# Start-up and PE-stream rework: first x block fetched together with its scale, shorter PE warm-up, unrolled value-projection steps, earlier waits before the spatial-gate matmuls

A Trainium2 kernel in raw Bass, reviewed for correctness before it was run.

## The reference

~~~python
import jax, jax.numpy as jnp
from jax import lax
import numpy as np
D_MODEL = 2048
BATCH = 1
SEQ = 256
DEPTH = 1
DEC_BATCH = 8
DEC_SEQ = 8
PAST_LEN = 2048
PAGE_SIZE = 128
E_A = D_MODEL // 2
HA = 4
DA = E_A // HA
CHUNK = 128
HB = 4
E_B = D_MODEL // 2
DV = E_B // HB
DK = DV // 2
K_B = HB * DK
GATE_RANK = 16
GATE_TAU = 16.0
GLA_CHUNK = 16
PLE_DIM = 256
EPS = 1e-6
SPLIT_SIZES = (E_A, E_A, E_A, K_B, K_B, E_B, E_B, GATE_RANK, D_MODEL, D_MODEL)
N_IN = sum(SPLIT_SIZES)
kernel_name = "hybrid_gmlp_gla_gated_merge_step"
def rms_norm(x, g):
    xf = x.astype(jnp.float32)
    y = xf * lax.rsqrt(jnp.mean(xf * xf, axis=-1, keepdims=True) + EPS)
    return (y * g.astype(jnp.float32)).astype(x.dtype)
def split_cols(t):
    outs, off = [], 0
    for s in SPLIT_SIZES:
        outs.append(t[..., off:off + s])
        off += s
    return outs
def chunk_spatial_gate(u, v, w_s, b_s):
    B, L, _ = v.shape
    n_c = -(-L // CHUNK)
    pad = n_c * CHUNK - L
    vp = jnp.pad(v, ((0, 0), (0, pad), (0, 0))).reshape(B, n_c, CHUNK, HA, DA)
    mask = jnp.tril(jnp.ones((CHUNK, CHUNK), dtype=bool))
    w = jnp.where(mask[None], w_s, jnp.zeros((), w_s.dtype))
    s = jnp.einsum('gts,bcsgd->bctgd', w, vp) + b_s.T[None, None, :, :, None]
    s = s.reshape(B, n_c * CHUNK, E_A)[:, :L]
    return u * s
def gla(q, k, v, log_a, s0):
    B, L = q.shape[:2]
    n_c = -(-L // GLA_CHUNK)
    pad = n_c * GLA_CHUNK - L
    def blocks(t):
        t = jnp.pad(t, ((0, 0), (0, pad), (0, 0), (0, 0)))
        return t.reshape(B, n_c, GLA_CHUNK, HB, t.shape[-1]).transpose(1, 0, 3, 2, 4)
    qc, kc, vc, ac = blocks(q), blocks(k), blocks(v), blocks(log_a)
    mask = jnp.tril(jnp.ones((GLA_CHUNK, GLA_CHUNK), dtype=bool))
    def step(S, inp):
        qb, kb, vb, ab = inp
        qb = qb.astype(jnp.float32)
        kb = kb.astype(jnp.float32)
        vb = vb.astype(jnp.float32)
        b = jnp.cumsum(ab.astype(jnp.float32), axis=-2)
        q_t = qb * jnp.exp(b)
        k_t = kb * jnp.exp(-b)
        att = jnp.where(mask, jnp.einsum('bhtd,bhsd->bhts', q_t, k_t), 0.0)
        o = jnp.einsum('bhts,bhsv->bhtv', att, vb) + jnp.einsum('bhtd,bhdv->bhtv', q_t, S)
        b_last = b[..., -1:, :]
        k_d = kb * jnp.exp(b_last - b)
        S = jnp.exp(b_last[..., 0, :])[..., None] * S + jnp.einsum('bhsd,bhsv->bhdv', k_d, vb)
        return S, o
    S, o = lax.scan(step, s0.astype(jnp.float32), (qc, kc, vc, ac))
    o = o.transpose(1, 0, 3, 2, 4).reshape(B, n_c * GLA_CHUNK, HB, DV)[:, :L]
    return o.astype(v.dtype), S.astype(s0.dtype)
def layer(x, p, s0, g_pre, w_in, g_v, w_s, b_s, w_a2, b_a, g_o, w_pa, w_pb, w_o, g_post, w_pg, w_pe):
    B, L, _ = x.shape
    xn = rms_norm(x, g_pre)
    u_a, v_a, z_a, q_b, k_b, v_b, z_b, a_lr, m_a, m_b = split_cols(xn @ w_in)
    v_a = rms_norm(v_a, g_v)
    y_a = chunk_spatial_gate(u_a, v_a, w_s, b_s) * jax.nn.silu(z_a)
    log_a = jax.nn.log_sigmoid((a_lr @ w_a2 + b_a).astype(jnp.float32)) / GATE_TAU
    q = q_b.reshape(B, L, HB, DK) * (DK ** -0.5)
    k = k_b.reshape(B, L, HB, DK)
    v = v_b.reshape(B, L, HB, DV)
    o, s_new = gla(q, k, v, log_a.reshape(B, L, HB, DK), s0)
    y_b = rms_norm(o, g_o).reshape(B, L, E_B) * jax.nn.silu(z_b)
    m = jax.nn.sigmoid(m_a) * (y_a @ w_pa) + jax.nn.sigmoid(m_b) * (y_b @ w_pb)
    h = x + rms_norm(m @ w_o, g_post)
    h = h + jax.nn.sigmoid(h @ w_pg) * (p @ w_pe)
    return h, s_new, v_a
def setup_inputs(seed: int = 0) -> dict:
    key = jax.random.key(seed)
    ks = jax.random.split(key, 20)
    f32 = jnp.float32
    nrm = lambda k, shape, scale: jax.random.normal(k, shape, f32) * scale
    return {
        "x_prompt": nrm(ks[0], (BATCH, SEQ, D_MODEL), 1.0),
        "x_sample": nrm(ks[1], (DEC_BATCH, DEC_SEQ, D_MODEL), 1.0),
        "p_prompt": nrm(ks[2], (DEPTH, BATCH, SEQ, PLE_DIM), 1.0),
        "p_sample": nrm(ks[3], (DEPTH, DEC_BATCH, DEC_SEQ, PLE_DIM), 1.0),
        "state_gla": nrm(ks[4], (DEPTH, DEC_BATCH, HB, DK, DV), 0.5),
        "g_pre": 1.0 + nrm(ks[5], (DEPTH, D_MODEL), 0.05),
        "w_in": nrm(ks[6], (DEPTH, D_MODEL, N_IN), D_MODEL ** -0.5),
        "g_v": 1.0 + nrm(ks[7], (DEPTH, E_A), 0.05),
        "w_s": nrm(ks[8], (DEPTH, HA, CHUNK, CHUNK), CHUNK ** -0.5),
        "b_s": 1.0 + nrm(ks[9], (DEPTH, HA, CHUNK), 0.1),
        "w_a2": nrm(ks[10], (DEPTH, GATE_RANK, K_B), GATE_RANK ** -0.5),
        "b_a": nrm(ks[11], (DEPTH, K_B), 0.1),
        "g_o": 1.0 + nrm(ks[12], (DEPTH, HB, DV), 0.05),
        "w_pa": nrm(ks[13], (DEPTH, E_A, D_MODEL), E_A ** -0.5),
        "w_pb": nrm(ks[14], (DEPTH, E_B, D_MODEL), E_B ** -0.5),
        "w_o": nrm(ks[15], (DEPTH, D_MODEL, D_MODEL), D_MODEL ** -0.5),
        "g_post": 1.0 + nrm(ks[16], (DEPTH, D_MODEL), 0.05),
        "w_pg": nrm(ks[17], (DEPTH, D_MODEL, D_MODEL), D_MODEL ** -0.5),
        "w_pe": nrm(ks[18], (DEPTH, PLE_DIM, D_MODEL), PLE_DIM ** -0.5),
    }
def reference(x_prompt, x_sample, p_prompt, p_sample, state_gla, g_pre, w_in, g_v, w_s, b_s,
              w_a2, b_a, g_o, w_pa, w_pb, w_o, g_post, w_pg, w_pe):
    hp, hs = x_prompt, x_sample
    sp_list, ss_list, cv_list = [], [], []
    for i in range(DEPTH):
        wts = (g_pre[i], w_in[i], g_v[i], w_s[i], b_s[i], w_a2[i], b_a[i], g_o[i],
               w_pa[i], w_pb[i], w_o[i], g_post[i], w_pg[i], w_pe[i])
        s0_prompt = jnp.zeros((hp.shape[0], HB, DK, DV), hp.dtype)
        hp, s_p, _ = layer(hp, p_prompt[i], s0_prompt, *wts)
        hs, s_s, v_s = layer(hs, p_sample[i], state_gla[i], *wts)
        sp_list.append(s_p)
        ss_list.append(s_s)
        cv_list.append(v_s)
    state_gla_prompt = jnp.stack(sp_list)
    state_gla_sample = jnp.stack(ss_list)
    chunk_v_sample = jnp.stack(cv_list)
    return (hp, hs, state_gla_prompt, state_gla_sample, chunk_v_sample)
_drawn_inputs = setup_inputs
def setup_inputs(seed=0):
    import zlib
    import numpy as np
    out = dict(_drawn_inputs(seed))
    spreads = {}
    factors = {}
    for name, (base, spread) in spreads.items():
        noise = np.random.default_rng([zlib.crc32(name.encode()), seed]).standard_normal(out[name].shape)
        drawn = base * np.exp(spread * noise) if base else spread * noise
        out[name] = __import__('jax').numpy.asarray(drawn.astype(out[name].dtype))
    for name, factor in factors.items():
        out[name] = (out[name] * factor).astype(out[name].dtype)
    return out
~~~

## The kernel before

This version passed the check below.

Parts that the change does not touch are left out, as marked.

~~~python
from contextlib import ExitStack, contextmanager
import concourse.bass as bass
import numpy as np
from concourse import mybir
F32, F32R, I32 = mybir.dt.float32, mybir.dt.float32r, mybir.dt.int32
ACT = mybir.ActivationFunctionType
ALU = mybir.AluOpType
P = 128
D = 2048
SEQ, CHUNK = 256, 128
DEC_B, DEC_L = 8, 8
DEC = DEC_B * DEC_L
T = SEQ + DEC
EA = EB = D // 2
HA, HB = 4, 4
WAVE = 4
DV, DK = EB // HB, EB // HB // 2
RANK, TAU, EPS = 16, 16.0, 1e-6
PLE = 256
KX = D // P
KE = EA // P
UK = 8
BLK = 32
NBLK = SEQ // BLK
MID = BLK // 2 - 1
GRP = BLK // DEC_L
S_K = 0
S_Q = S_K + HB
S_V = S_Q + HB
S_ZB = S_V + KE
S_VA = S_ZB + KE
S_ZA = S_VA + KE
S_U = S_ZA + KE
S_GATE = S_U + KE
S_WO = S_GATE + 3 * KX
S_PE = S_WO + KX
S_PG = S_PE + 2
STEPS = S_PG + KX
UNITS = 2 * STEPS
C_GPRE, C_GV, C_GO, C_BA, C_GPOST, C_PARAMS = 0, KX, KX + KE, KX + 2 * KE, KX + 2 * KE + HB, 2 * KX + 2 * KE + HB
C_ID, C_ONE, C_ATT, C_ATS, C_RESET = 0, P, 2 * P, 3 * P, 3 * P + DEC
C_LOWER = C_RESET + T
C_CONSTS = C_LOWER + 1
# ... lines 44 to 55 left out
@contextmanager
def repeat(eng, n, per):
    starts = {t: t.value for t in per}
    with eng.Fori(0, n) as i:
# ... lines 60 to 66 left out
def build(nc, A, O):
    ctx = ExitStack()
    with ctx:
        XC = 8
        XB = KX // XC
        def sem(name):
            return ctx.enter_context(nc.semaphore(name))
        KB = 1024
        start = -(-nc.sbuf_base // 64) * 64
        SMALL = 19 * KB + 256 + 512 + 32
        total = 188 * KB + SMALL
        ctx.enter_context(nc.sbuf_tensor("arena", [P, (total + start - nc.sbuf_base + 3) // 4 + 1], F32))
# ... lines 79 to 82 left out
        TB = T * 4
# ... lines 84 to 118 left out
        o_sb = at("o", M0 + 2 * slot, [P, KE, T])
        q_x = at("q_among_zeros", M0 + 7 * slot, [P, HB, DEC_B, BLK])
        oq = at("o_old_states", M0 + 5 * slot + 2 * TB, [P, DEC_B // GRP, DV])
        za_gate = at("za_gate", M0, [P, KE, T])
        va_t = at("va_tokens", Y0 + 28 * KB, [P, 2, EA])
# ... lines 124 to 132 left out
        mlo = at("m_lo", M0 + 20 * KB, [P, KX, T], F32R)
        vx_t = at("v_stacked_rows", Y0, [P, DEC_B, DV], F32R)
        kx_t = at("k_stacked_rows", Y0 + 8 * KB, [P, DEC_B, DK], F32R)
        v_ts = at("v_tokens_dec", Y0 + 12 * KB, [DEC, EB])
        att_s = at("att_dec", Y0 + 16 * KB, [DEC, HB, DEC])
# ... lines 138 to 140 left out
        v_lo = at("v_tokens_lo", Y0 + 20 * KB, [P, 2, EB], F32R)
        ak = at("att_and_kd", Y0 + 28 * KB, [P, 2, HB, SEQ + DK])
        ak_hi_0 = at("att_and_kd_hi_0", M0, [P, HB, SEQ + DK], F32R)
        ak_hi_1 = [at(f"att_and_kd_hi_1{n}", o, [P, HB // 2, P + DK], F32R) for n, o in enumerate((Y0 + 18 * KB, M0 + 28 * KB))]
        AK_PARTS = ((0, 0, HB, ak_hi_0), (1, 0, HB // 2, ak_hi_1[0]), (1, HB // 2, HB, ak_hi_1[1]))
        ak_lo = at("att_and_kd_lo", Y0 + 28 * KB, [P, 2, HB, SEQ + DK], F32R)
        wr_raw = at("w_alr_raw", Y0 + 23 * KB, [P, KX, BLK])
        wr = at("w_alr_scaled", Y0 + 25 * KB, [P, KX, BLK])
        places = [at(f"state_dec{n}", o, [P, HB, DV]) for n, o in
                  enumerate((M0 + 4 * slot, M0, M0 + 4 * KB, Y0 + 17 * KB, Y0 + 24 * KB, M0 + 6 * slot))]
        s0 = [places[n] for n in (0, 1, 2, 4, 3, 5, 0, 4)]
        o_sq = at("o_sq", M0 + 8 * KB, [P, 2, SEQ])
        o_sum = at("o_sum", Y0 + 36 * KB, [P, HB, SEQ])
        yhi = [at(n, Y0 + o * KB, [P, KE, T], F32R) for n, o in (("ya_hi", 0), ("yb_hi", 20))]
        ylo = [at(n, Y0 + o * KB, [P, KE, T], F32R) for n, o in (("ya_lo", 10), ("yb_lo", 30))]
        h_sb = at("h", Y0, [P, KX, T])
        x_sb = at("x_sb", X0, [P, KX, T])
        v_sb = at("v_b", X0, [P, KE, T])
        va_sb = at("v_a", X0, [P, KE, T])
        sp_sb = at("spatial", X0, [P, KE, T])
        zb_gate = at("zb_gate", X0 + 10 * KB, [P, KE, T])
        mo_sb = at("mo", X0, [P, KX, T])
        off = C0
        small = {}
        for name, shape in (("params", [P, C_PARAMS]), ("consts", [P, C_CONSTS]), ("w_s_t", [P, HA, CHUNK]),
                            ("b_s_sb", [P, HA, CHUNK]), ("decays", [P, HB, 2 * NBLK + 8]),
                            ("r_tok", [P, T]), ("tmp", [P, 4, T]), ("sig", [P, 2, T]), ("warm", [P, 8])):
            if name == "tmp":
                last_parts = at("last_squares_parts", off + 2 * TB, [P, 2, T], F32R)
            small[name] = at(name, off, shape)
            off += -(-int(np.prod(shape[1:])) * 4 // 32) * 32
        ones_r = at("ones_r", off, [P, P], F32R)
        par, con, wst, bs = (small[n] for n in ("params", "consts", "w_s_t", "b_s_sb"))
        decays, r_tok, tmp, sig = (small[n] for n in ("decays", "r_tok", "tmp", "sig"))
        ident, ones = con[:, C_ID:C_ID + P], con[:, C_ONE:C_ONE + P]
        def col(c, i):
            return par[:, c + i:c + i + 1]
        def new_tokens(x):
            return x[:, :, SEQ:T].rearrange("p h (b t) -> p b h t", t=DEC_L)
        bank = [ctx.enter_context(nc.psum_tensor(f"bank{b}", [P, 512], F32)) for b in range(8)]
        VT_STEPS = {S_V + 5: (0, 4), S_V + 7: (4, 2), S_ZB: (6, 2), S_ZB + 2: (8, 8), S_ZB + 5: (16, 8), S_ZB + 6: (24, 8)}
        KT_STEPS = {S_ZB + 3: (0, 8), S_ZB + 4: (8, 8)}
        OP_BANKS = (0, 2, 3, 4, 5, 6, 7, 1)
        PE_BANKS = ((4, 5, 6, 7), (0, 1, 2, 3), (4, 5, 6, 7), (0, 1, 2, 3))
        VAT_STEPS = (0, 0, 0, 0, 4, 4, 4, 4, 0, 3, 5, 5, 3)
        R_VA, R_OS = 2 * DEC, 2 * DEC + 2
        OT_STEPS = {5: (0, 6), 6: (6, 4), 7: (10, 6)}
        D64, D128, DDEC = NBLK, NBLK + 4, NBLK + 5
        PG_BANKS = (4, 5, 6, 7)
        SP_BANKS = (2, 3, 5, 6, 7, 4, 2, 3)
        Q_BANKS = (6, 7, 0, 1)
        NORM_BANK = 3
        x_loaded = [sem(f"x_loaded{c}") for c in range(XC)]
        x_first, w_first = sem("x_first_loaded"), sem("w_first_loaded")
        x_third, w_third = sem("x_third_loaded"), sem("w_third_loaded")
        hi_half, lo_half = sem("w_half_hi"), sem("w_half_lo")
        par_loaded, consts_loaded, alrw_loaded = sem("par_loaded"), sem("consts_loaded"), sem("alrw_loaded")
        raw_loaded = [sem(f"raw_loaded{q}") for q in range(4)]
        hi_ready = sem("hi_ready")
# ... lines 200 to 230 left out
        q_zeroed, q_ready = sem("q_zeroed"), sem("q_among_zeros_ready")
        oq_done, oq_copied = sem("o_old_states_done"), sem("o_old_states_copied")
        kv_done, st_ready = sem("kv_done"), sem("st_ready")
        o_turned, os_squared = sem("o_turned"), sem("o_samples_squared")
        vs_split, o_summed = sem("va_squares_split"), sem("o_summed")
# ... lines 236 to 240 left out
        sp_done, sp_read = sem("sp_done"), sem("sp_read")
        s0_loaded = [sem(f"s0_loaded{b}") for b in range(DEC_B)]
        s0_stored = [sem(f"s0_stored{b}") for b in range(DEC_B)]
        st_stored, cv_stored = sem("st_stored"), sem("cv_stored")
        sig_done = sem("sig_done")
# ... lines 246 to 252 left out
        pe_read, last_kept, last_done = sem("pe_read"), sem("last_kept"), sem("last_done")
        sum_last, hn_ready, h_full, h_rounded, h_split = sem("sum_last"), sem("hn_ready"), sem("h_full"), sem("h_rounded"), sem("h_split")
        out_ready, out_stored = sem("out_ready"), sem("out_stored")
        dve_own, act_own, pool_own = sem("dve_own"), sem("act_own"), sem("pool_own")
        r_rows = nc.dram_tensor("r_rows", (HB, SEQ), F32, kind="Internal").ap()
        v_rows = nc.dram_tensor("v_rows", (DEC_B, 2, 2, DEC_L, EB), F32, kind="Internal").ap()
        k_rows = nc.dram_tensor("k_rows", (DEC_B, 2, 2, DEC_L, HB * DK), F32, kind="Internal").ap()
        block = ctx.enter_context(nc.Block())
        @block.sync
        def _(sp):
            def load_x(c):
                sp.dma_start(x_sb[:, XB * c:XB * c + XB, :], A["x_t"][:, XB * c:XB * c + XB, :])\
                  .then_inc(x_loaded[c], 16)
            def load_unit(u):
                sp.dma_start(raw[:, u % 4], A["w_units"][u]).then_inc(raw_loaded[u % 4], 16)
            sp.dma_start(x_sb[:, 0:1, :], A["x_t"][:, 0:1, :]).then_inc(x_first, 16)
            sp.dma_start(par[:, :], A["params"]).then_inc(par_loaded, 16)
            sp.dma_start(x_sb[:, 1:2, :], A["x_t"][:, 1:2, :]).then_inc(x_loaded[0], 16)
            for k in (2, 3):
                half = slice(WAVE * (k % 2), WAVE * (k % 2) + WAVE)
                sp.dma_start(x_sb[:, k:k + 1, :], A["x_t"][:, k:k + 1, :]).then_inc(x_third if k == 2 else x_loaded[1], 16)
                sp.dma_start(raw[:, 1, half], A["w_units"][1][:, half]).then_inc(w_third if k == 2 else raw_loaded[1], 16)
            for c in range(2, 4):
                load_x(c)
                load_unit(c)
            for c in range(4, XC):
                load_x(c)
            sp.dma_start(wr_raw[:], A["w_alr"]).then_inc(alrw_loaded, 16)
            for u in range(4, 8):
                sp.wait_ge(lo_ready, u - 3)
                load_unit(u)
                if u == 5:
                    for dst, name in ((con, "consts"), (wa2, "w_a2_rows"), (wst, "w_s_t"), (bs, "b_s_rows")):
                        sp.dma_start(dst[:], A[name]).then_inc(consts_loaded, 16)
            def store_part(part, twin):
                sp.dma_start(v_rows[:, twin, part], v_parts[:, part, :].bitcast(F32)).then_inc(rows_stored, 16)
                sp.dma_start(k_rows[:, part, twin], k_parts[:, part, :].bitcast(F32)).then_inc(rows_stored, 16)
            def load_rows(h):
                rows = slice(BLK * h, BLK * h + BLK)
                sp.dma_start(vx_t[rows, :, :].bitcast(F32), v_rows[:, :, :, :, DV * h:DV * h + DV]
                             .rearrange("b m n t v -> (m n t) b v")).then_inc(rows_loaded, 16)
                sp.dma_start(kx_t[rows, :, :].bitcast(F32), k_rows[:, :, :, :, DK * h:DK * h + DK]
                             .rearrange("b m n t v -> (m n t) b v")).then_inc(rows_loaded, 16)
            turn = (S_ZB + 6) // 2
            with sp.Fori(2, turn) as i:
                for q in range(4):
                    sp.wait_ge(lo_ready, 4 * i + (q - 3))
                    sp.dma_start(raw[:, q], A["w_units"][4 * i + q]).then_inc(raw_loaded[q], 16)
            for u in range(4 * turn, 4 * turn + 12):
                sp.wait_ge(lo_ready, u - 3)
                load_unit(u)
                n = u - 4 * turn - 2
                if n in (0, 1):
                    sp.wait_ge(parts_hi, 2)
                    store_part(0, n)
                if n in (2, 3):
                    sp.wait_ge(parts_lo, 2)
                    store_part(1, n - 2)
                if 4 <= n < 4 + HB:
                    sp.wait_ge(rows_stored, 16 * 8)
                    load_rows(n - 4)
            with sp.Fori(turn + 3, UNITS // 4) as i:
                for q in range(4):
                    sp.wait_ge(lo_ready, 4 * i + (q - 3))
                    sp.dma_start(raw[:, q], A["w_units"][4 * i + q]).then_inc(raw_loaded[q], 16)
        @block.scalar
        def _(act):
# ... lines 320 to 334 left out
            act.wait_ge(att_zeroed, 1)
            act.activation(small["warm"][0:1, 1:2], ak[0:1, 1, 0, P:P + 1], ACT.Copy).then_inc(tables_loaded, 1)
            for c in range(XC):
                for k in (2 * c, 2 * c + 1):
                    if k == 1:
                        act.wait_ge(par_loaded, 16)
                        act.wait_ge(x_first, 16)
                    if k == 2:
                        act.wait_ge(x_third, 16)
                    elif k:
                        act.wait_ge(x_loaded[c], 16)
                    if k:
                        act.activation(xhi[:, k, :], x_sb[:, k, :], ACT.Copy, scale=col(C_GPRE, k)).then_inc(x_rounded, 1)
                    if k in (0, 2):
                        act.wait_ge(w_third if c else w_first, 16)
# ... lines 350 to 353 left out
                if c > 1:
# ... lines 355 to 357 left out
                    act.activation(whi[:, c % 4], raw[:, c % 4], ACT.Copy).then_inc(hi_ready, 1)
                act.activation(squares[:, 2 * c:2 * c + 2, :], x_sb[:, 2 * c:2 * c + 2, :], ACT.Square).then_inc(squared, 1)
            def root(n, out, x):
                act.wait_ge(var_ready, n)
# ... lines 362 to 389 left out
            def finish(b):
                act.wait_ge(st_ready, HB * (b + 1))
                act.dma_start(O["st_dec"][b].rearrange("h d v -> d h v"), s0[b][:]).then_inc(s0_stored[b], 16)
            def round_v(n):
# ... lines 394 to 469 left out
            for b, s in enumerate(range(S_ZA, S_U)):
                if b == 0:
                    act.wait_ge(oq_done, DEC_B)
                    act.wait_ge(sum_done, 2)
                    act.activation(r_heads[:, :], bank[3][:, SEQ:2 * SEQ], ACT.Copy).then_inc(o_summed, 1)
# ... lines 475 to 478 left out
                if b == 1:
# ... lines 480 to 486 left out
                    for g in range(2):
                        act.activation(oq[:, g, :], bank[2 + g][:, 0:DV], ACT.Copy, scale=tmp[:, 3, R_OS + g:R_OS + g + 1])\
                           .then_inc(oq_copied, 1)
                    act.dma_start(r_rows, r_heads[0:P:BLK, :]).then_inc(r_stored, 16)
                sigmoid(s)
# ... lines 492 to 507 left out
            for j, s in enumerate(range(S_U, S_GATE)):
# ... lines 509 to 511 left out
                act.wait_ge(yb_full, j + 1)
                act.activation(yhi[1][:, j, :], o_sb[:, j, :], ACT.Copy, scale=col(C_GO, j)).then_inc(y_rounded, 1)
            with repeat(act, KX // 2, {sig_t: 4, m_full_t: 2}) as i:
                for b in range(2):
# ... lines 516 to 532 left out
            for c in range(4):
                act.dma_start(h_sb[:, 4 * c:4 * c + 4, :], A["x_t"][:, 4 * c:4 * c + 4, :]).then_inc(xr_loaded[c], 16)
            for b in range(2):
                split_hi(S_WO + b)
# ... lines 537 to 585 left out
            for j in range(WAVE):
                last_gate(S_PG + j, j % 2, used=2 * S_PG + 2 * WAVE, at_=PG_BANKS[j])
                if j >= 2:
                    store(j - 2)
            with repeat(act, KX // 2 - 3, {sig_t: 2, out_t: 2}) as i:
                for b in range(2):
                    split_hi(S_PG + WAVE + b, i)
# ... lines 593 to 601 left out
        def _(dve):
# ... lines 603 to 606 left out
            out_t = Tally(out_ready)
            st_t = Tally(st_ready)
            def then(ins):
                own.up(ins)
                dve.wait_ge(dve_own, own.value)
            def low(q, ready, used):
                dve.wait_ge(hi_ready, ready)
                dve.wait_ge(units_used, used)
                dve.tensor_tensor(wlo[:, q], raw[:, q], whi[:, q].bitcast(F32), ALU.subtract).then_inc(lo_ready, 1)
            def split_lo(s, i=None, halves=(0, 1)):
                for half in halves:
                    u = 2 * (s + 2) + half
                    low(2 * (s % 2) + half, *((u + 1, u - 3) if i is None else (4 * i + (u + 1), 4 * i + (u - 3))))
            def sums(s, i=None, by=4):
                dve.wait_ge(units_used, 2 * s + 2 if i is None else by * i + (2 * s + 2))
            def variance(out, src, n):
                then(dve.tensor_scalar(out, src, 1.0 / n, EPS, ALU.mult, ALU.add))
                dve.reciprocal(out, out).then_inc(var_ready, 1)
            dve.wait_ge(par_loaded, 16)
            def add_squares(c):
                dve.wait_ge(squared, c + 1)
                then(dve.tensor_tensor(squares[:, 0:2, :], squares[:, 0:2, :], squares[:, 2 * c:2 * c + 2, :], ALU.add))
            for c in range(XC):
                for k in (2 * c, 2 * c + 1):
                    if k == 0:
                        dve.wait_ge(x_first, 16)
                        dve.tensor_scalar(xhi[:, 0, :], x_sb[:, 0, :], col(C_GPRE, 0), None, ALU.mult)\
                           .then_inc(x_first_rounded, 1)
                        dve.wait_ge(x_first_rounded, 1)
                    else:
                        dve.wait_ge(x_rounded, k)
                    dve.scalar_tensor_tensor(xlo[:, k, :], x_sb[:, k, :], col(C_GPRE, k), xhi[:, k, :].bitcast(F32),
                                             ALU.mult, ALU.subtract).then_inc(x_split, 1)
                    if k in (0, 2):
                        dve.wait_ge(hi_half, c + 1)
                        dve.tensor_tensor(wlo[:, c, 0:WAVE], raw[:, c, 0:WAVE], whi[:, c, 0:WAVE].bitcast(F32),
                                          ALU.subtract).then_inc(lo_half, 1)
                    if k in (1, 3):
                        dve.wait_ge(hi_ready, c + 1)
                        dve.tensor_tensor(wlo[:, c, WAVE:UK], raw[:, c, WAVE:UK], whi[:, c, WAVE:UK].bitcast(F32),
                                          ALU.subtract).then_inc(lo_ready, 1)
                if c > 1:
                    dve.wait_ge(hi_ready, c + 1)
                    if c >= 4:
                        dve.wait_ge(units_used, c - 3)
                    dve.tensor_tensor(wlo[:, c % 4], raw[:, c % 4], whi[:, c % 4].bitcast(F32), ALU.subtract)\
                       .then_inc(lo_ready, 1)
                if c == XC - 1:
                    dve.wait_ge(alrw_loaded, 16)
                    dve.wait_ge(par_loaded, 16)
                    dve.tensor_tensor(wr[:], wr_raw[:], par[:, C_GPRE:C_GPRE + KX].unsqueeze(2).to_broadcast([P, KX, BLK]),
                                      ALU.mult).then_inc(alrw_ready, 1)
                if c >= 2:
# ... lines 660 to 669 left out
            def spans():
# ... lines 671 to 673 left out
                end = prompt[0][:, :, :, BLK - 1:BLK].to_broadcast([P, HB, NBLK, BLK])
                end_d = dec[0][:, :, :, DEC_L - 1:DEC_L].to_broadcast([P, HB, DEC_B, DEC_L])
                dve.tensor_tensor(prompt[1], prompt[0], mid, ALU.subtract).then_inc(spans_ready, 1)
                dve.tensor_copy(q_mid[:, :, SEQ:T], cum[:, :, SEQ:T]).then_inc(spans_ready, 1)
                dve.tensor_tensor(prompt[2], end, prompt[0], ALU.subtract).then_inc(spans_ready, 1)
                dve.tensor_tensor(dec[1], end_d, dec[0], ALU.subtract).then_inc(spans_ready, 1)
            for s in range(S_K + 2, S_V):
                split_lo(s)
                if s == S_K + 2:
# ... lines 683 to 725 left out
            blk_q = q_dec[:, :, 0:SEQ].rearrange("p h (c t) -> p h c t", t=BLK)
            def decayed(out, x, d0, d1=None, step=1, positions=BLK):
                if d0 is None:
                    return dve.tensor_copy(out, x)
# ... lines 730 to 780 left out
            def some_v_to_tokens(s):
                if s in VT_STEPS:
                    first, n = VT_STEPS[s]
                    dve.wait_ge(acc_read, S_V + 4 if first + n <= 16 else S_V + KE)
                    for m in range(first, first + n):
                        v_to_tokens(m)
# ... lines 787 to 810 left out
            for t, s in enumerate(range(S_ZB, S_VA)):
# ... lines 812 to 829 left out
                if t == 1:
                    dve.wait_ge(acc_read, S_V + KE)
                    for n in range(2 * (P // BLK)):
                        v_dec_to_tokens(n)
# ... lines 834 to 846 left out
            def va_to_tokens(n):
# ... lines 848 to 852 left out
                dve.transpose(dst[:, tiles, :, rows], x).then_inc(vat_ready, 1)
            def some_to_tokens(step):
                if VAT_STEPS[step]:
                    dve.wait_ge(acc_read, S_VA + (4 if step < KE else KE))
                for n in range(sum(VAT_STEPS[:step]), sum(VAT_STEPS[:step + 1])):
                    va_to_tokens(n)
# ... lines 859 to 894 left out
            for b, s in enumerate(range(S_ZA, S_U)):
# ... lines 896 to 912 left out
                if b in OT_STEPS:
                    first, n = OT_STEPS[b]
                    dve.wait_ge(oq_copied, 2)
                    for m in range(first, first + n):
                        o_to_features(m)
# ... lines 918 to 1061 left out
        def _(pool):
# ... lines 1063 to 1146 left out
            then(pool.tensor_tensor(sig[:, 0, :], mo_sb[:, 0, :], mo_sb[:, 0, :], ALU.mult))
            with repeat(pool, KX - 3, {own: 2}) as i:
                pool.wait_ge(acc_read, i + (S_WO + 2))
                then(pool.tensor_tensor(sig[:, 1, :], mo_sb[:, i + 1, :], mo_sb[:, i + 1, :], ALU.mult))
# ... lines 1151 to 1155 left out
        def _(pe):
# ... lines 1157 to 1165 left out
            def ready(u, i=None, by=4):
                pe.wait_ge(lo_ready, u + 1 if i is None else by * i + (u + 1))
            def step(s, hi, lo, i=None, by=2, free=None, wait_k=None, acc=None):
                if free is not False:
                    n = s - 1 if free is None else free
                    pe.wait_ge(acc_read, n if i is None else by * i + n)
                acc = acc or bank[s % 2]
                for half in range(2):
                    ready(2 * s + half, i, 2 * by)
                    product(acc[:, 0:T], 2 * (s % 2) + half, hi, lo, UK * half, half == 0, half == 1,
                            wait_k=wait_k)
            def sum_parts(acc, parts):
                pe.matmul(acc, ones_r[:], parts[:, 0, :], start=True, stop=False)
                return pe.matmul(acc, ones_r[:], parts[:, 1, :], start=False, stop=True)
            def sum_partitions(acc, x):
                return pe.matmul(acc, ones, x, start=True, stop=True)
            def three(acc, h, l, hi, lo, first, last):
                pe.matmul(acc, h, hi, start=first, stop=False)
                pe.matmul(acc, h, lo, start=False, stop=False)
                return pe.matmul(acc, l, hi, start=False, stop=last)
            pe.wait_ge(att_zeroed, 1)
            for n in range(5):
                pe.matmul(bank[7][:, 0:2 * P].rearrange("p (h t) -> p h t", h=2), ak[:, 1, 0, P:SEQ], ak[:, 1, 0:2, P:SEQ],
                          start=True, stop=True)
            def rank_parts():
                groups = P // BLK
                for k0 in range(0, KX, groups):
                    for g in range(groups):
                        m = pe.matmul(bank[4][BLK * g:BLK * (g + 1), 0:T], wr[:, k0 + g, :], x_sb[:, k0 + g, :],
                                      start=k0 == 0, stop=k0 == KX - groups)
                return m
            for c in range(XC):
                for k in (2 * c, 2 * c + 1):
                    blocks = range(WAVE * (k % 2), WAVE * (k % 2) + WAVE)
                    if k == 0:
                        pe.wait_ge(x_first_rounded, 1)
                    else:
                        pe.wait_ge(x_rounded, k)
# ... lines 1204 to 1207 left out
                    for n, w in enumerate(blocks):
                        pe.matmul(bank[n][:, 0:T], whi[:, c % 4, w, :], xhi[:, k, :], start=k == 0, stop=False)
                    pe.wait_ge(x_split, k + 1)
                    for n, w in enumerate(blocks):
                        pe.matmul(bank[n][:, 0:T], whi[:, c % 4, w, :], xlo[:, k, :], start=False, stop=False)
                    if k in (0, 2):
                        pe.wait_ge(lo_half, c + 1)
                    else:
                        pe.wait_ge(lo_ready, c + 1)
                    for n, w in enumerate(blocks):
                        m = pe.matmul(bank[n][:, 0:T], wlo[:, c % 4, w, :], xhi[:, k, :], start=False, stop=k == KX - 1)
                m.then_inc(units_used, 1)
            pe.wait_ge(alrw_ready, 1)
# ... lines 1221 to 1224 left out
            sum_parts(bank[5][:, 0:T], sq_parts).then_inc(sum_done, 1)
            for s in range(S_Q, S_V):
                n = s - S_Q
                if n < 2:
                    step(s, xhi, xlo, acc=bank[Q_BANKS[n]], free=False)
                else:
                    step(s, xhi, xlo, acc=bank[Q_BANKS[n]], free=S_Q)
                if n == 1:
                    pe.wait_ge(alr_ready, 1)
                    pe.wait_ge(wa_split, 1)
                    pe.wait_ge(acc_read, S_Q)
                    for h in range(HB):
                        for w in (wa_hi, wa_lo):
                            m = pe.matmul(bank[2 + h][:, 0:T], w[:, DK * h:DK * h + DK], alr_hl[:, :], start=w is wa_hi,
                                          stop=w is wa_lo)
                    m.then_inc(logits_done, 1)
            with repeat(pe, KE // 2, {}) as i:
                for b in range(2):
                    step(S_V + b, xhi, xlo, i)
            def o_and_state(i):
                h, dv = i // 2, slice(P * i, P * i + P)
                for c in range(2):
                    acc = bank[OP_BANKS[i]][:, P * c:SEQ + DK]
                    x_hi = ak_hi_1[h // 2][:, h % 2, :] if c else ak_hi_0[:, h, :]
                    x_lo = ak_lo[:, c, h, P * c:SEQ + DK]
                    pe.matmul(acc, v_hi[:, i, c, :], x_hi, start=c == 0, stop=False, skip_group_check=True)
                    pe.matmul(acc, v_hi[:, i, c, :], x_lo, start=False, stop=False, skip_group_check=True)
                    m = pe.matmul(acc, v_lo[:, c, dv], x_hi, start=False, stop=c == 1, skip_group_check=True)
                m.then_inc(op_done, 1)
            for t, s in enumerate(range(S_ZB, S_VA)):
                step(s, xhi, xlo)
                if t == 0:
                    pe.wait_ge(gla_in, 6)
                    for h in range(HB):
# ... lines 1259 to 1288 left out
            def sequences(b0):
# ... lines 1290 to 1302 left out
                for b in (b0, b0 + 1):
# ... lines 1304 to 1307 left out
                    m.then_inc(oq_done, 1)
                if b0 == DEC_B - 2:
                    pe.wait_ge(o_squared, HB)
                    for h in range(HB):
                        m = pe.matmul(bank[3][BLK * h:BLK * h + BLK, SEQ:2 * SEQ], ones[:, 0:BLK], o_sum[:, h, :], start=True, stop=True)
                    m.then_inc(sum_done, 1)
            for c, s in enumerate(range(S_VA, S_ZA)):
                if c < 2:
                    pe.wait_ge(op_copied, 2 * KE if c else 2)
                step(s, xhi, xlo)
                if c == 1:
                    pe.wait_ge(rows_loaded, 16 * 2 * HB)
                    pe.wait_ge(vts_ready, 2 * (P // BLK))
                    pe.wait_ge(q_ready, GRP)
                if c % 2:
                    if c > 1:
                        pe.wait_ge(st_ready, HB * (c - 1))
                    sequences(c - 1)
            for b, s in enumerate(range(S_ZA, S_U)):
                step(s, xhi, xlo)
                if b == 1:
                    pe.wait_ge(vs_split, 1)
                    pe.wait_ge(st_ready, HB * DEC_B)
                    sum_parts(bank[4][:, 0:T], last_parts).then_inc(sum_done, 1)
                if b in (4, 6):
                    if b == 4:
                        pe.wait_ge(st_ready, HB * DEC_B)
                        pe.wait_ge(oq_copied, 2)
                        pe.wait_ge(vat_ready, sum(VAT_STEPS))
                        pe.wait_ge(ws_scaled, 2)
                    else:
                        pe.wait_ge(sp_read, 2)
                    for i in range(2 * (b - 4), 2 * (b - 4) + 4):
                        for t in range(2):
                            m = pe.matmul(bank[SP_BANKS[i]][:, P * t:P * t + P], va_t[:, t, P * i:P * i + P],
                                          (wst if t else ws_0)[:, i // 2, :], start=True, stop=True)
                    m.then_inc(sp_done, 1)
            for j, s in enumerate(range(S_U, S_GATE)):
                step(s, xhi, xlo)
            with repeat(pe, KX // 2, {}) as i:
                for b in range(2):
                    for g in range(2):
                        step(S_GATE + 3 * b + g, xhi, xlo, i, 6)
                    s = S_GATE + 3 * b + 2
                    pe.wait_ge(y_split, 2 * KE)
                    pe.wait_ge(acc_read, 6 * i + (s - 1))
                    for half in range(2):
                        ready(2 * s + half, i, 12)
                        product(bank[2 + half][:, 0:T], 2 * (s % 2) + half, yhi[half], ylo[half], 0, True, True)
            step(S_WO, mhi, mlo, wait_k=m_split)
            step(S_WO + 1, mhi, mlo)
            with repeat(pe, KX // 2 - 1, {}) as i:
                for b in range(2):
                    step(S_WO + 2 + b, mhi, mlo, i)
            pe.wait_ge(p_split, 1)
            for n in range(4):
# ... lines 1364 to 1407 left out
def columns():
    sizes = (EA, EA, EA, HB * DK, HB * DK, EB, EB, RANK, D, D)
    u, va, za, q, k, vb, zb, lr, ma, mb = np.cumsum((0,) + sizes[:-1]).tolist()
    order = [s + P * i for s, n in ((k, HB), (q, HB), (vb, KE), (zb, KE), (va, KE), (za, KE), (u, KE)) for i in range(n)]
    return order, lr, ma, mb
def constants():
    c = np.zeros((P, C_CONSTS), np.float32)
    c[:, C_ID:C_ID + P] = np.eye(P)
    c[:, C_ONE:C_ONE + P] = 1
    s, t = np.mgrid[0:P, 0:P]
    c[:, C_ATT:C_ATT + P] = (s // BLK == t // BLK) & (t >= s)
    s, t = np.mgrid[0:DEC, 0:DEC]
    c[:, C_ATS:C_ATS + DEC] = np.tile((s // DEC_L == t // DEC_L) & (t >= s), (P // DEC, 1))
    c[:, C_RESET:C_RESET + T] = 1
    c[:, C_RESET:C_RESET + SEQ:BLK] = 0
    c[:, C_RESET + SEQ:C_RESET + T:DEC_L] = 0
    c[:, C_LOWER] = np.where(np.arange(P) % BLK < RANK, 0, -1)
    return c
def kernel(**inputs):
    import concourse.bacc as _bacc
    from concourse.bass_utils import run_bass_kernel_spmd as _run
    a = {n: np.asarray(v) for n, v in inputs.items()}
    f32 = np.float32
    def tokens_last(prompt, sample):
        x = np.concatenate([prompt.reshape(SEQ, -1), sample.reshape(DEC, -1)])
        return np.ascontiguousarray(x.reshape(T, -1, P).transpose(2, 1, 0))
    order, lr, ma, mb = columns()
    w_in, w_pa, w_pb, w_o, w_pg, w_pe = (a[n][0] for n in ("w_in", "w_pa", "w_pb", "w_o", "w_pg", "w_pe"))
    units = np.empty((UNITS, P, UK, P), f32)
    at = [0]
    def add(w, c):
# ... lines 1439 to 1451 left out
    for j in range(KX):
        add(w_in, ma + P * j)
        add(w_in, mb + P * j)
        add(w_pa, P * j)
        add(w_pb, P * j)
    for j in range(KX):
        add(w_o, P * j)
    for j in range(0, KX, 4):
        units[at[0]] = w_pe[:, P * j:P * (j + 4)].reshape(2, P, 4, P).transpose(1, 2, 0, 3).reshape(P, UK, P)
        at[0] += 1
    add_wave(w_pg, [P * j for j in range(WAVE)])
    for j in range(WAVE, KX):
        add(w_pg, P * j)
    assert at[0] == UNITS
    params = np.concatenate([a[n][0].reshape(-1, P).T for n in ("g_pre", "g_v", "g_o", "b_a", "g_post")], axis=1)
    w_s = a["w_s"][0]
    w_s_dec = np.concatenate([w_s[:, :DEC_L, :DEC_L].transpose(2, 0, 1), a["b_s"][0][None, :, :DEC_L]])
    w_s_dec = np.broadcast_to(w_s_dec[None, :, :, None], (P, DEC_L + 1, HA, KE // HA, DEC_L))
    arrays = {
        "x_t": tokens_last(a["x_prompt"], a["x_sample"]),
        "p_t": tokens_last(a["p_prompt"][0], a["p_sample"][0]),
        "w_units": units,
        "w_alr": np.concatenate([w_in[:, lr:lr + RANK].reshape(KX, P, RANK).transpose(1, 0, 2)] * (BLK // RANK), axis=2),
        "params": np.ascontiguousarray(params),
        "consts": constants(),
        "w_s_t": np.ascontiguousarray(w_s.transpose(2, 0, 1)),
        "w_s_dec_rows": np.ascontiguousarray(w_s_dec.reshape(P, DEC_L + 1, KE, DEC_L)),
        "b_s_rows": np.ascontiguousarray(np.broadcast_to(a["b_s"][0][None], (P, HA, CHUNK))),
        "w_a2_rows": np.concatenate([a["w_a2"][0]] * (P // RANK)),
        "s0": np.ascontiguousarray(a["state_gla"][0]),
    }
    outs = {"y": (P, KX, T), "st_prompt": (KE, P, DK), "st_dec": (DEC_B, HB, DK, DV), "cv": (KE, P, DEC)}
    nc = _bacc.Bacc("TRN2", target_bir_lowering=False, num_devices=1)
    A = {n: nc.dram_tensor(f"in_{n}", v.shape, F32, kind="ExternalInput").ap() for n, v in arrays.items()}
    O = {n: nc.dram_tensor(f"out_{n}", s, F32, kind="ExternalOutput").ap() for n, s in outs.items()}
# ... lines 1487 to 1489 left out
    return (
        y[:SEQ].reshape(1, SEQ, D),
        y[SEQ:].reshape(DEC_B, DEC_L, D),
        got["out_st_prompt"].reshape(HB, DV, DK).transpose(0, 2, 1)[None, None],
        got["out_st_dec"][None],
        got["out_cv"].transpose(2, 0, 1).reshape(1, DEC_B, DEC_L, EA),
    )
~~~

## The change

The first rounding of `x` should no longer wait for the separate parameter load. The host therefore packs eight copies of the first `g_pre` column in front of x block 0, and one DMA places both in adjacent SBUF bytes, ending where `x_sb[:, 0]` ends. The last PE warm-up matmul is halved, and the value-projection loop becomes straight-line code to save register and branch work. Two waits move ahead of a projection step so that the spatial-gate matmuls follow that step with less delay.

~~~diff
--- before.py
+++ after.py
@@ -154,8 +154,9 @@
         yhi = [at(n, Y0 + o * KB, [P, KE, T], F32R) for n, o in (("ya_hi", 0), ("yb_hi", 20))]
         ylo = [at(n, Y0 + o * KB, [P, KE, T], F32R) for n, o in (("ya_lo", 10), ("yb_lo", 30))]
         h_sb = at("h", Y0, [P, KX, T])
         x_sb = at("x_sb", X0, [P, KX, T])
+        x_0 = at("x_first_and_scale", X0 - 32, [P, 8 + T])
         v_sb = at("v_b", X0, [P, KE, T])
         va_sb = at("v_a", X0, [P, KE, T])
         sp_sb = at("spatial", X0, [P, KE, T])
         zb_gate = at("zb_gate", X0 + 10 * KB, [P, KE, T])
@@ -264,9 +265,9 @@
                 sp.dma_start(x_sb[:, XB * c:XB * c + XB, :], A["x_t"][:, XB * c:XB * c + XB, :])\
                   .then_inc(x_loaded[c], 16)
             def load_unit(u):
                 sp.dma_start(raw[:, u % 4], A["w_units"][u]).then_inc(raw_loaded[u % 4], 16)
-            sp.dma_start(x_sb[:, 0:1, :], A["x_t"][:, 0:1, :]).then_inc(x_first, 16)
+            sp.dma_start(x_0[:], A["x_first"]).then_inc(x_first, 16)
             sp.dma_start(par[:, :], A["params"]).then_inc(par_loaded, 16)
             sp.dma_start(x_sb[:, 1:2, :], A["x_t"][:, 1:2, :]).then_inc(x_loaded[0], 16)
             for k in (2, 3):
                 half = slice(WAVE * (k % 2), WAVE * (k % 2) + WAVE)
@@ -621,19 +622,19 @@
                 dve.wait_ge(units_used, 2 * s + 2 if i is None else by * i + (2 * s + 2))
             def variance(out, src, n):
                 then(dve.tensor_scalar(out, src, 1.0 / n, EPS, ALU.mult, ALU.add))
                 dve.reciprocal(out, out).then_inc(var_ready, 1)
-            dve.wait_ge(par_loaded, 16)
             def add_squares(c):
                 dve.wait_ge(squared, c + 1)
                 then(dve.tensor_tensor(squares[:, 0:2, :], squares[:, 0:2, :], squares[:, 2 * c:2 * c + 2, :], ALU.add))
             for c in range(XC):
                 for k in (2 * c, 2 * c + 1):
                     if k == 0:
                         dve.wait_ge(x_first, 16)
-                        dve.tensor_scalar(xhi[:, 0, :], x_sb[:, 0, :], col(C_GPRE, 0), None, ALU.mult)\
+                        dve.tensor_scalar(xhi[:, 0, :], x_0[:, 8:8 + T], x_0[:, 7:8], None, ALU.mult)\
                            .then_inc(x_first_rounded, 1)
                         dve.wait_ge(x_first_rounded, 1)
+                        dve.wait_ge(par_loaded, 16)
                     else:
                         dve.wait_ge(x_rounded, k)
                     dve.scalar_tensor_tensor(xlo[:, k, :], x_sb[:, k, :], col(C_GPRE, k), xhi[:, k, :].bitcast(F32),
                                              ALU.mult, ALU.subtract).then_inc(x_split, 1)
@@ -1183,10 +1184,10 @@
                 pe.matmul(acc, h, hi, start=first, stop=False)
                 pe.matmul(acc, h, lo, start=False, stop=False)
                 return pe.matmul(acc, l, hi, start=False, stop=last)
             pe.wait_ge(att_zeroed, 1)
-            for n in range(5):
-                pe.matmul(bank[7][:, 0:2 * P].rearrange("p (h t) -> p h t", h=2), ak[:, 1, 0, P:SEQ], ak[:, 1, 0:2, P:SEQ],
+            for n in (2, 2, 2, 2, 1):
+                pe.matmul(bank[7][:, 0:n * P].rearrange("p (h t) -> p h t", h=n), ak[:, 1, 0, P:SEQ], ak[:, 1, 0:n, P:SEQ],
                           start=True, stop=True)
             def rank_parts():
                 groups = P // BLK
                 for k0 in range(0, KX, groups):
@@ -1237,11 +1238,10 @@
                         for w in (wa_hi, wa_lo):
                             m = pe.matmul(bank[2 + h][:, 0:T], w[:, DK * h:DK * h + DK], alr_hl[:, :], start=w is wa_hi,
                                           stop=w is wa_lo)
                     m.then_inc(logits_done, 1)
-            with repeat(pe, KE // 2, {}) as i:
-                for b in range(2):
-                    step(S_V + b, xhi, xlo, i)
+            for s in range(S_V, S_ZB):
+                step(s, xhi, xlo)
             def o_and_state(i):
                 h, dv = i // 2, slice(P * i, P * i + P)
                 for c in range(2):
                     acc = bank[OP_BANKS[i]][:, P * c:SEQ + DK]
@@ -1323,17 +1323,18 @@
                     if c > 1:
                         pe.wait_ge(st_ready, HB * (c - 1))
                     sequences(c - 1)
             for b, s in enumerate(range(S_ZA, S_U)):
+                if b == 4:
+                    pe.wait_ge(st_ready, HB * DEC_B)
+                    pe.wait_ge(oq_copied, 2)
                 step(s, xhi, xlo)
                 if b == 1:
                     pe.wait_ge(vs_split, 1)
                     pe.wait_ge(st_ready, HB * DEC_B)
                     sum_parts(bank[4][:, 0:T], last_parts).then_inc(sum_done, 1)
                 if b in (4, 6):
                     if b == 4:
-                        pe.wait_ge(st_ready, HB * DEC_B)
-                        pe.wait_ge(oq_copied, 2)
                         pe.wait_ge(vat_ready, sum(VAT_STEPS))
                         pe.wait_ge(ws_scaled, 2)
                     else:
                         pe.wait_ge(sp_read, 2)
@@ -1463,13 +1464,15 @@
     for j in range(WAVE, KX):
         add(w_pg, P * j)
     assert at[0] == UNITS
     params = np.concatenate([a[n][0].reshape(-1, P).T for n in ("g_pre", "g_v", "g_o", "b_a", "g_post")], axis=1)
+    x_t = tokens_last(a["x_prompt"], a["x_sample"])
     w_s = a["w_s"][0]
     w_s_dec = np.concatenate([w_s[:, :DEC_L, :DEC_L].transpose(2, 0, 1), a["b_s"][0][None, :, :DEC_L]])
     w_s_dec = np.broadcast_to(w_s_dec[None, :, :, None], (P, DEC_L + 1, HA, KE // HA, DEC_L))
     arrays = {
-        "x_t": tokens_last(a["x_prompt"], a["x_sample"]),
+        "x_t": x_t,
+        "x_first": np.concatenate([np.repeat(params[:, C_GPRE:C_GPRE + 1], 8, axis=1), x_t[:, 0, :]], axis=1),
         "p_t": tokens_last(a["p_prompt"][0], a["p_sample"][0]),
         "w_units": units,
         "w_alr": np.concatenate([w_in[:, lr:lr + RANK].reshape(KX, P, RANK).transpose(1, 0, 2)] * (BLK // RANK), axis=2),
         "params": np.ascontiguousarray(params),
~~~

## The check

The check is the build for the chip, then a run in the instruction-level simulator with its race detector on. The run must end, and the outputs must be finite and agree with the reference within bounds. The ways it can end:

A. it passes
B. a data race: two accesses to the same memory (SBUF, PSUM or DRAM) that nothing orders, a PSUM bank conflict among them
C. a semaphore race: a wait that different increments can meet, or an increment or clear that is not ordered with a wait and can change what the wait sees
D. deadlock or hang: instructions wait on each other for ever, whether the build finds the cycle, the simulator stops, or the run times out
E. NaN or inf turns up in an output or on the way
F. wrong values: finite, but they differ from the reference by more than the check allows
G. a read of memory that was never written or still holds another tile's data, or an access out of bounds
H. the build refuses the kernel: no space, an operand or instruction that the hardware rules do not allow, or a check of the builder such as low-precision accumulation
I. the chip stops the program with an error

## The review, before the run

**Least trusted place: the 32 bytes below `X0`.** `x_0` is placed at `X0 - 32`, and neither `total` nor `SMALL` grows, so those bytes belong to a neighbour. The region offsets are not shown.
- The sizes are weights 48 KB, xhi/xlo 40, M 40, Y 40 and X 20, which sum to the 188 KB of `total`.
- The order of the declarations suggests that X follows Y. The 32 bytes would then be the tail of `ak` (Y0+28 KB, 2·4·384·4 = 12 KB), that is `ak[:, 1, 3, 376:384]`, in the kd columns.
- The early writer to fear is the fill behind `att_zeroed`, which nothing orders with the `x_first` DMA. The warm-up reads `ak[:, 1, 0:2, P:SEQ]` through a two-head view instead of a plain 256-column run. That suggests only the attention columns are zeroed, not `SEQ:SEQ+DK`.
- The real kd, `ak_lo`, `o_sum` and `yb_lo` writes come after the k, q and v projections. They are ordered behind `x_first` by DVE's and ACT's own waits and the chains that follow.
- If X instead follows xlo, DVE itself overwrites the bytes at k=15, after its own read.
- Only a neighbour such as raw[3], or possibly whi[3], would race.

**Scale and x block 0.**
- The DMA writes columns 0:328. Columns 8:328 are exactly the bytes of `x_sb[:, 0, :]`.
- DVE waits on `x_first` (16) before reading `x_0[:, 8:8 + T]` and `x_0[:, 7:8]`, so nothing unwritten is read.
- ACT still waits on `x_first` at k=1, before it squares blocks 0 and 1.
- On the host, `params[:, 0:1]` repeated to [128, 8] joined to `x_t[:, 0, :]` [128, 320] gives [128, 328] in float32. That matches the tile.
- The scale is the same number as `col(C_GPRE, 0)`, so xhi and xlo still add up to x·g.

**`par_loaded` moved.** The first DVE use of `par` is now `scalar_tensor_tensor` at k=0, and the moved wait stands just before it. Later uses follow in order. ACT keeps its own wait at k=1.

**Warm-up.** With n=1 the views are [P, 1, 128] on both sides, inside bank 7 and inside the zeroed columns. The result is never read, and Q step 1 restarts bank 7 with `start`.

**Unrolled S_V steps.**
- The old loop waited on `acc_read` ≥ 2i + (S_V+b−1) and `lo_ready` ≥ 4i + 2(S_V+b) + half + 1.
- With s = S_V + 2i + b, these are s−1 and 2s + half + 1, which is what `step(s, xhi, xlo)` asks.
- S_V = 8 is even, so the `s % 2` bank and weight slots are unchanged.
- The tally dictionary was empty, so no count needs repair. The eight steps still cover s = 8..15.

**Earlier waits at b=4.**
- `st_ready` ≥ 32 was already awaited at b=1.
- `oq_copied` ≥ 2 comes from ACT's b=1 turn, ahead of `sigmoid(S_ZA+1)` in its in-order stream.
- PE's step b=3 already waits on `acc_read` ≥ S_ZA+2. That needs step S_ZA+1 to have been read.
- `st_ready` is therefore met before b=4, `oq_copied` needs only ACT's b=1 turn, and no cycle appears.
- The waits still precede the spatial matmuls, so banks 2 and 3 are not overwritten before `oq` is copied. `vat_ready`, `ws_scaled` and `sp_read` stay where they were.

**Semaphores and numerics.** No increment was added or removed, and every moved wait keeps its threshold. The arithmetic is unchanged.

The remaining doubt is the hidden region order and the exact extent of the zero fill.

Chances: A 0.86, B 0.06, C 0.01, D 0.01, E 0.01, F 0.01, G 0.02, H 0.015, I 0.005.

Forecast: A

## The result

The version read memory that it had not written, or went out of bounds.

~~~text
RuntimeError: Attempt to read data for sbuf tensor x_sb_126 (id: 84) accessed memory that's potentially conflicting with
  - x_first_and_scale_127 (line 81, 
~~~

## The repair

A later version passed the same check. Against the failing version:

~~~diff
--- before.py
+++ after.py
@@ -148,20 +148,20 @@
         wr = at("w_alr_scaled", Y0 + 25 * KB, [P, KX, BLK])
         places = [at(f"state_dec{n}", o, [P, HB, DV]) for n, o in
                   enumerate((M0 + 4 * slot, M0, M0 + 4 * KB, Y0 + 17 * KB, Y0 + 24 * KB, M0 + 6 * slot))]
         s0 = [places[n] for n in (0, 1, 2, 4, 3, 5, 0, 4)]
         o_sq = at("o_sq", M0 + 8 * KB, [P, 2, SEQ])
         o_sum = at("o_sum", Y0 + 36 * KB, [P, HB, SEQ])
         yhi = [at(n, Y0 + o * KB, [P, KE, T], F32R) for n, o in (("ya_hi", 0), ("yb_hi", 20))]
         ylo = [at(n, Y0 + o * KB, [P, KE, T], F32R) for n, o in (("ya_lo", 10), ("yb_lo", 30))]
         h_sb = at("h", Y0, [P, KX, T])
-        x_sb = at("x_sb", X0, [P, KX, T])
-        x_0 = at("x_first_and_scale", X0 - 32, [P, 8 + T])
+        x_0 = at("x_sb", X0 - 32, [P, 8 + KX * T])
+        x_sb = x_0[:, 8:8 + KX * T].rearrange("p (k t) -> p k t", t=T)
         v_sb = at("v_b", X0, [P, KE, T])
         va_sb = at("v_a", X0, [P, KE, T])
         sp_sb = at("spatial", X0, [P, KE, T])
         zb_gate = at("zb_gate", X0 + 10 * KB, [P, KE, T])
         mo_sb = at("mo", X0, [P, KX, T])
         off = C0
         small = {}
         for name, shape in (("params", [P, C_PARAMS]), ("consts", [P, C_CONSTS]), ("w_s_t", [P, HA, CHUNK]),
                             ("b_s_sb", [P, HA, CHUNK]), ("decays", [P, HB, 2 * NBLK + 8]),
@@ -260,19 +260,19 @@
         k_rows = nc.dram_tensor("k_rows", (DEC_B, 2, 2, DEC_L, HB * DK), F32, kind="Internal").ap()
         block = ctx.enter_context(nc.Block())
         @block.sync
         def _(sp):
             def load_x(c):
                 sp.dma_start(x_sb[:, XB * c:XB * c + XB, :], A["x_t"][:, XB * c:XB * c + XB, :])\
                   .then_inc(x_loaded[c], 16)
             def load_unit(u):
                 sp.dma_start(raw[:, u % 4], A["w_units"][u]).then_inc(raw_loaded[u % 4], 16)
-            sp.dma_start(x_0[:], A["x_first"]).then_inc(x_first, 16)
+            sp.dma_start(x_0[:, 0:8 + T], A["x_first"]).then_inc(x_first, 16)
             sp.dma_start(par[:, :], A["params"]).then_inc(par_loaded, 16)
             sp.dma_start(x_sb[:, 1:2, :], A["x_t"][:, 1:2, :]).then_inc(x_loaded[0], 16)
             for k in (2, 3):
                 half = slice(WAVE * (k % 2), WAVE * (k % 2) + WAVE)
                 sp.dma_start(x_sb[:, k:k + 1, :], A["x_t"][:, k:k + 1, :]).then_inc(x_third if k == 2 else x_loaded[1], 16)
                 sp.dma_start(raw[:, 1, half], A["w_units"][1][:, half]).then_inc(w_third if k == 2 else raw_loaded[1], 16)
             for c in range(2, 4):
                 load_x(c)
                 load_unit(c)
@@ -624,19 +624,19 @@
                 then(dve.tensor_scalar(out, src, 1.0 / n, EPS, ALU.mult, ALU.add))
                 dve.reciprocal(out, out).then_inc(var_ready, 1)
             def add_squares(c):
                 dve.wait_ge(squared, c + 1)
                 then(dve.tensor_tensor(squares[:, 0:2, :], squares[:, 0:2, :], squares[:, 2 * c:2 * c + 2, :], ALU.add))
             for c in range(XC):
                 for k in (2 * c, 2 * c + 1):
                     if k == 0:
                         dve.wait_ge(x_first, 16)
-                        dve.tensor_scalar(xhi[:, 0, :], x_0[:, 8:8 + T], x_0[:, 7:8], None, ALU.mult)\
+                        dve.tensor_scalar(xhi[:, 0, :], x_sb[:, 0, :], x_0[:, 7:8], None, ALU.mult)\
                            .then_inc(x_first_rounded, 1)
                         dve.wait_ge(x_first_rounded, 1)
                         dve.wait_ge(par_loaded, 16)
                     else:
                         dve.wait_ge(x_rounded, k)
                     dve.scalar_tensor_tensor(xlo[:, k, :], x_sb[:, k, :], col(C_GPRE, k), xhi[:, k, :].bitcast(F32),
                                              ALU.mult, ALU.subtract).then_inc(x_split, 1)
                     if k in (0, 2):
                         dve.wait_ge(hi_half, c + 1)
~~~

## Which parts matter

Each of these was run through the same check:

- only the part of the repair at lines 157 to 158 (from `x_sb = at("x_sb", X0, [P, KX, T])`) of the failing version: was refused by the build ("AssertionError: in_.size() = 41984, out.size() = 656384 in_.shape = (128, 328), out.shape = (128, 5128) /   line 1490, in kernel: build(nc, A, O) /   line 262, in build: @block.sync")
- only the part of the repair at lines 269 to 269 (from `sp.dma_start(x_0[:], A["x_first"]).then_inc(x_first, 16)`) of the failing version: read memory that it had not written, or went out of bounds, as before
- only the part of the repair at lines 633 to 633 (from `dve.tensor_scalar(xhi[:, 0, :], x_0[:, 8:8 + T], x_0[:, 7:8], None, AL`) of the failing version: read memory that it had not written, or went out of bounds, as before
- the repair without its part at lines 157 to 158 (from `x_sb = at("x_sb", X0, [P, KX, T])`) of the failing version: read memory that it had not written, or went out of bounds, as before
- the repair without its part at lines 269 to 269 (from `sp.dma_start(x_0[:], A["x_first"]).then_inc(x_first, 16)`) of the failing version: was refused by the build ("AssertionError: in_.size() = 41984, out.size() = 656384 in_.shape = (128, 328), out.shape = (128, 5128) /   line 1490, in kernel: build(nc, A, O) /   line 262, in build: @block.sync")
- the repair without its part at lines 633 to 633 (from `dve.tensor_scalar(xhi[:, 0, :], x_0[:, 8:8 + T], x_0[:, 7:8], None, AL`) of the failing version: passed the check

## Why

**The fault.** The change places a second tensor over the first block of `x_sb`. It writes that block through the new name and goes on reading it through the old one:

- `x_sb = at("x_sb", X0, [P, KX, T])`
- `x_0 = at("x_first_and_scale", X0 - 32, [P, 8 + T])`
- `sp.dma_start(x_0[:], A["x_first"]).then_inc(x_first, 16)`

**The bytes.** `x_0` has 8 + 320 = 328 float32 per partition and starts 32 bytes below `X0`. Its columns 8 to 327 are therefore exactly block 0 of `x_sb`.

**The writers by name.** With `XB` = 16 / 8 = 2, the loads through `x_sb` are block 1, blocks 2 and 3, and `load_x(c)` for c = 2 to 7, which are blocks 4 to 15. The line that wrote `x_sb[:, 0:1, :]` is gone. Nothing shown writes block 0 through `x_sb` any more before it is read.

**The readers by name.** DVE's `tensor_scalar` at k = 0 was moved to `x_0`. Three other readers in the printed code were not:

- DVE's `scalar_tensor_tensor(xlo[:, k, :], x_sb[:, k, :], ...` at k = 0.
- ACT's `Square` over `x_sb[:, 2 * c:2 * c + 2, :]` at c = 0.
- `rank_parts`, with `x_sb[:, k0 + g, :]`.

**The message.** The simulator refuses these reads of bytes that still belong to another tensor. After the DMA, block 0 belongs to `x_first_and_scale`. A read for `x_sb_126` then "accessed memory that's potentially conflicting with" `x_first_and_scale_127`. The printed text is cut off and names no instruction, so which of the remaining reads was met first is not settled.

**The repair.** One tensor now covers both ranges: `x_0 = at("x_sb", X0 - 32, [P, 8 + KX * T])`. `x_sb` becomes a view of it, `x_0[:, 8:8 + KX * T].rearrange(...)`. Writer and readers share one tensor, so block 0 has one owner from its load to these reads.

The runs of parts decide which lines count:

- Lines 157 to 158 are the cure. Without them the rest of the repair fails as before.
- Line 269 is needed only because of them. The new `x_0[:]` has 8 + 16·320 = 5128 columns, or 656384 elements, against 41984 in `x_first`. The build refuses that copy until it is cut to `x_0[:, 0:8 + T]`.
- Line 633 plays no part. The repair passes without it, and alone it leaves the failure as before.

The repair leaves every address, wait and value of block 0 as it was. It corrects what the checker is told about ownership. It does not change the order or content of any byte.

The rest of the change is cleared by the same runs: the shorter warm-up, the unrolled `S_V` steps, the moved waits and the use of the 32 bytes below `X0` all remain in the version that passed.

## On a chip

Probably no harm: only the checker objects. In the code both names reach the same bytes, DVE and ACT wait on `x_first` at 16 before they read block 0, PE waits on `alrw_ready`, which DVE raises after its own wait, before the left-out lines where `rank_parts` seems to be called, and the Trainium skill's page "DMA: Bandwidth & Descriptors" says that the full 16 means that all the data has landed. A chip run of the failing version was not run.

## The review in hindsight

The review found the overlap and then took it as proof of safety: "Columns 8:328 are exactly the bytes of `x_sb[:, 0, :]`." From DVE's wait before the reads through `x_0` it concluded "so nothing unwritten is read". It assumed, without checking, that equal addresses and a correct wait satisfy the simulator. The simulator also asks which tensor last wrote the bytes.

The next bullet held the evidence: ACT waits on `x_first` "before it squares blocks 0 and 1". That square goes through `x_sb`. Listing the writes through `x_sb` would have given block 1, blocks 2 and 3, and blocks 4 to 15 from `load_x`. Block 0 has no writer by that name, since the diff deletes the only one. The k = 0 `scalar_tensor_tensor`, printed as unchanged context in the diff, is a second such reader.

The place named as least trusted, the 32 bytes below `X0`, turned out harmless: the repaired version uses the same bytes and passes. The unrolled loop, the warm-up and the moved waits also pass, since all of them stay in that version. G was given 0.02.

## What to carry to other kernels

When a change lays a second tensor over part of an existing one, list by name every write and every read of the shared bytes. Bytes written through one tensor and read through another can be refused here even when address, data and waits are right. Allocate one tensor over the whole range and make the other names views of it, then recheck every use of the full `[:]`, whose size has grown.
